# Prologue rebalanced across engines: constant loads, first weight splits, first-norm scaling and the modulation sums

A Trainium2 kernel in raw Bass, reviewed for correctness before it was run.

## The reference

~~~python
import jax, jax.numpy as jnp
from jax import lax
import numpy as np
D_MODEL = 1024
BATCH = 1
SEQ = 1024
DEPTH = 1
CHUNK = 64
RET_HEADS = 8
RET_DQK = 64
RET_DV = 128
SB_HEADS = 8
SB_DH = 64
SB_BLOCK = 128
D_FF = 4 * D_MODEL
ROPE_BASE = 10000.0
EPS = 1e-6
RET_QK = RET_HEADS * RET_DQK
RET_V = RET_HEADS * RET_DV
SB_W = SB_HEADS * SB_DH
IN_SPLITS = (RET_QK, RET_QK, RET_V, RET_V, SB_W, SB_W, SB_W, D_MODEL, D_MODEL)
D_IN = 2 * RET_QK + 2 * RET_V + 3 * SB_W + 2 * D_MODEL
kernel_name = "hybrid_retention_stickbreaking_block"
def rmsnorm(x, g):
    xf = x.astype(jnp.float32)
    y = xf * lax.rsqrt(jnp.mean(xf * xf, axis=-1, keepdims=True) + EPS)
    return y * g
def modulate(h, shift, scale):
    return h * (1.0 + scale[:, None, :]) + shift[:, None, :]
def rotary(x, pos):
    d = x.shape[-1]
    inv_freq = ROPE_BASE ** (-jnp.arange(0, d, 2, dtype=jnp.float32) / d)
    ang = pos.astype(jnp.float32)[..., None] * inv_freq
    cos = jnp.cos(ang)[:, :, None, :]
    sin = jnp.sin(ang)[:, :, None, :]
    x1, x2 = x[..., : d // 2], x[..., d // 2:]
    return jnp.concatenate([x1 * cos - x2 * sin, x1 * sin + x2 * cos], axis=-1)
def retention(q, k, v, pos):
    B, S = q.shape[0], q.shape[1]
    nc = S // CHUNK
    q = rotary(q.astype(jnp.float32), pos)
    k = rotary(k.astype(jnp.float32), pos) * (RET_DQK ** -0.5)
    v = v.astype(jnp.float32)
    log_gamma = jnp.log1p(-(2.0 ** (-5.0 - jnp.arange(RET_HEADS, dtype=jnp.float32))))
    qc = q.reshape(B, nc, CHUNK, RET_HEADS, RET_DQK)
    kc = k.reshape(B, nc, CHUNK, RET_HEADS, RET_DQK)
    vc = v.reshape(B, nc, CHUNK, RET_HEADS, RET_DV)
    idx = jnp.arange(CHUNK, dtype=jnp.float32)
    intra_decay = jnp.exp(jnp.abs(idx[:, None] - idx[None, :])[None] * log_gamma[:, None, None])
    scores = jnp.einsum('bnihd,bnjhd->bnhij', qc, kc) * intra_decay
    intra = jnp.einsum('bnhij,bnjhe->bnihe', scores, vc)
    k_to_end = jnp.exp((CHUNK - 1.0 - idx)[:, None] * log_gamma[None, :])
    kv = jnp.einsum('bnjhd,jh,bnjhe->nbhde', kc, k_to_end, vc)
    chunk_decay = jnp.exp(CHUNK * log_gamma)[None, :, None, None]
    def step(state, kv_n):
        return state * chunk_decay + kv_n, state
    _, s_prev = lax.scan(step, jnp.zeros(kv.shape[1:], jnp.float32), kv)
    q_from_start = jnp.exp((idx + 1.0)[:, None] * log_gamma[None, :])
    cross = jnp.einsum('bnihd,ih,nbhde->bnihe', qc, q_from_start, s_prev)
    return (intra + cross).reshape(B, S, RET_HEADS, RET_DV)
def stick_breaking(q, k, v):
    S = q.shape[1]
    scale = SB_DH ** -0.5
    q = q.astype(jnp.float32)
    k = k.astype(jnp.float32)
    v = v.astype(jnp.float32)
    outs = []
    for blk in range(S // SB_BLOCK):
        t0 = blk * SB_BLOCK
        t1 = t0 + SB_BLOCK
        z = jnp.einsum('bthd,bshd->bhts', q[:, t0:t1], k[:, :t1]) * scale
        t_idx = t0 + jnp.arange(SB_BLOCK)
        s_idx = jnp.arange(t1)
        valid = s_idx[None, :] < t_idx[:, None]
        log_1m = jnp.where(valid, -jax.nn.softplus(z), 0.0)
        log_stick = lax.cumsum(log_1m, axis=3, reverse=True) - log_1m
        a = jnp.where(valid, jnp.exp(jax.nn.log_sigmoid(z) + log_stick), 0.0)
        outs.append(jnp.einsum('bhts,bshd->bthd', a, v[:, :t1]))
    return jnp.concatenate(outs, axis=1)
def setup_inputs(seed: int = 0) -> dict:
    key = jax.random.key(seed)
    ks = jax.random.split(key, 18)
    nrm = jax.random.normal
    f32 = jnp.float32
    x = nrm(ks[0], (BATCH, SEQ, D_MODEL), f32)
    c = nrm(ks[1], (BATCH, D_MODEL), f32)
    offset = jax.random.randint(ks[2], (BATCH, 1), 0, 256, dtype=jnp.int32) * CHUNK
    positions = (offset + jnp.arange(SEQ, dtype=jnp.int32)[None, :]).astype(jnp.int32)
    ada_w = nrm(ks[3], (DEPTH, D_MODEL, 6 * D_MODEL), f32) * D_MODEL ** -0.5
    ada_b = 0.01 * nrm(ks[4], (DEPTH, 6 * D_MODEL), f32)
    pre_mix_g = 1.0 + 0.02 * nrm(ks[5], (DEPTH, D_MODEL), f32)
    post_mix_g = 1.0 + 0.02 * nrm(ks[6], (DEPTH, D_MODEL), f32)
    pre_ffn_g = 1.0 + 0.02 * nrm(ks[7], (DEPTH, D_MODEL), f32)
    post_ffn_g = 1.0 + 0.02 * nrm(ks[8], (DEPTH, D_MODEL), f32)
    w_in = nrm(ks[9], (DEPTH, D_MODEL, D_IN), f32) * D_MODEL ** -0.5
    ret_gn_g = 1.0 + 0.02 * nrm(ks[10], (DEPTH, RET_V), f32)
    w_ret_branch = nrm(ks[11], (DEPTH, RET_V, D_MODEL), f32) * RET_V ** -0.5
    w_sb_branch = nrm(ks[12], (DEPTH, SB_W, D_MODEL), f32) * SB_W ** -0.5
    w_out = nrm(ks[13], (DEPTH, D_MODEL, D_MODEL), f32) * D_MODEL ** -0.5
    w_ff1 = nrm(ks[14], (DEPTH, D_MODEL, D_FF), f32) * D_MODEL ** -0.5
    w_ff2 = nrm(ks[15], (DEPTH, D_FF, D_MODEL), f32) * D_FF ** -0.5
    return {"x": x, "c": c, "positions": positions, "ada_w": ada_w, "ada_b": ada_b,
            "pre_mix_g": pre_mix_g, "post_mix_g": post_mix_g, "pre_ffn_g": pre_ffn_g,
            "post_ffn_g": post_ffn_g, "w_in": w_in, "ret_gn_g": ret_gn_g,
            "w_ret_branch": w_ret_branch, "w_sb_branch": w_sb_branch, "w_out": w_out,
            "w_ff1": w_ff1, "w_ff2": w_ff2}
def reference(x, c, positions, ada_w, ada_b, pre_mix_g, post_mix_g, pre_ffn_g, post_ffn_g,
              w_in, ret_gn_g, w_ret_branch, w_sb_branch, w_out, w_ff1, w_ff2):
    out_dtype = x.dtype
    B, S, _ = x.shape
    split_pts = [int(p) for p in np.cumsum(IN_SPLITS)[:-1]]
    h_res = x.astype(jnp.float32)
    for l in range(DEPTH):
        mod = jax.nn.silu(c.astype(jnp.float32)) @ ada_w[l] + ada_b[l]
        sh1, sc1, gt1, sh2, sc2, gt2 = jnp.split(mod, 6, axis=-1)
        h = modulate(rmsnorm(h_res, pre_mix_g[l]), sh1, sc1)
        proj = h @ w_in[l]
        q_r, k_r, v_r, g_r, q_s, k_s, v_s, a_r, a_s = jnp.split(proj, split_pts, axis=-1)
        ret = retention(q_r.reshape(B, S, RET_HEADS, RET_DQK),
                        k_r.reshape(B, S, RET_HEADS, RET_DQK),
                        v_r.reshape(B, S, RET_HEADS, RET_DV), positions)
        mu = jnp.mean(ret, axis=-1, keepdims=True)
        var = jnp.mean(jnp.square(ret - mu), axis=-1, keepdims=True)
        ret = (ret - mu) * lax.rsqrt(var + EPS) * ret_gn_g[l].reshape(RET_HEADS, RET_DV)
        ret = jax.nn.silu(g_r) * ret.reshape(B, S, RET_V)
        sb = stick_breaking(q_s.reshape(B, S, SB_HEADS, SB_DH),
                            k_s.reshape(B, S, SB_HEADS, SB_DH),
                            v_s.reshape(B, S, SB_HEADS, SB_DH)).reshape(B, S, SB_W)
        mixed = (jax.nn.sigmoid(a_r) * (ret @ w_ret_branch[l])
                 + jax.nn.sigmoid(a_s) * (sb @ w_sb_branch[l]))
        y = mixed @ w_out[l]
        h_res = h_res + gt1[:, None, :] * rmsnorm(y, post_mix_g[l])
        h2 = modulate(rmsnorm(h_res, pre_ffn_g[l]), sh2, sc2)
        f = jnp.square(jax.nn.relu(h2 @ w_ff1[l])) @ w_ff2[l]
        h_res = h_res + gt2[:, None, :] * rmsnorm(f, post_ffn_g[l])
    return h_res.astype(out_dtype)
_drawn_inputs = setup_inputs
def setup_inputs(seed=0):
    import zlib
    import numpy as np
    out = dict(_drawn_inputs(seed))
    spreads = {}
    factors = {'ada_b': 3.199,
     'pre_mix_g': 3.441,
     'post_mix_g': 4.805,
     'pre_ffn_g': 53.121,
     'post_ffn_g': 81.11,
     'ret_gn_g': 60.729}
    for name, (base, spread) in spreads.items():
        noise = np.random.default_rng([zlib.crc32(name.encode()), seed]).standard_normal(out[name].shape)
        drawn = base * np.exp(spread * noise) if base else spread * noise
        out[name] = __import__('jax').numpy.asarray(drawn.astype(out[name].dtype))
    for name, factor in factors.items():
        out[name] = (out[name] * factor).astype(out[name].dtype)
    return out
~~~

## The kernel before

This version passed the check below.

Parts that the change does not touch are left out, as marked.

~~~python
import math
from contextlib import ExitStack
import numpy as np
import concourse.bass as bass
from concourse import mybir
P = 128
D = 1024
S = 1024
T = S // P
KC = D // P
HALF = 512
CHUNK = 64
RET_HEADS, RET_DK, RET_DV = 8, 64, 128
SB_DH = 64
EPS = 1e-6
IN_SPLITS = (512, 512, 1024, 1024, 512, 512, 512, D, D)
PIECE = 2048
RAW = PIECE // 2
STICK_G, STICK_TILES = 2, 16
GATE_G, GATE_TILES = 2, 16
RET_G, RET_TILES = 4, 20
MERGE_G, MERGE_TILES = 4, 8
OUT_G, OUT_TILES = 8, 4
FF_G, FF_TILES = 8, 36
FF_UNITS, FF_PRODS, FF_EVS = 11, 7, 32
PC_STICK = 0
PC_GATE = PC_STICK + 3 * STICK_G
PC_RET = PC_GATE + 3 * GATE_G
PC_MERGE = PC_RET + 3 * RET_G
PC_OUT = PC_MERGE + 2 * MERGE_G
PC_FF = PC_OUT + OUT_G
PIECES = PC_FF + 4 * FF_G
TL_STICK = 1
TL_GATE = TL_STICK + STICK_G * STICK_TILES
TL_RET = TL_GATE + GATE_G * GATE_TILES
TL_MERGE = TL_RET + RET_G * RET_TILES
TL_OUT = TL_MERGE + MERGE_G * MERGE_TILES
TL_FF = TL_OUT + OUT_G * OUT_TILES
EA_STICK = 0
EA_GATE = EA_STICK + 16 * STICK_G
EA_RET = EA_GATE + 8 * GATE_G
EA_MERGE = EA_RET + 8 * RET_G
EA_OUT = EA_MERGE + 4 * MERGE_G
EA_FF = EA_OUT + OUT_TILES * OUT_G
EV_GATE = 0
EV_RET = EV_GATE + 8 * GATE_G
EV_MERGE = EV_RET + 12 * RET_G
ADA_V = 8
RAW_STICK = 0
RAW_STICK_IT = 6
RAW_GATE = RAW_STICK + STICK_G * RAW_STICK_IT
RAW_RET = RAW_GATE + 6 * GATE_G
RAW_MERGE = RAW_RET + 6 * RET_G
RAW_OUT = RAW_MERGE + 4 * MERGE_G
RAW_FF = RAW_OUT + 2 * OUT_G
C_C, C_PREMIX, C_PREFFN, C_ADAB, C_GN = 0, 8, 16, 24, 72
C_KDEC, C_ROW2, C_ROW, C_CHUNK, C_FREQ, C_END = 80, 88, 96, 104, 108, 140
MIX = [(c, slice(0, S)) for c in range(6)] + [(c, slice(th * HALF, (th + 1) * HALF)) for th in range(2) for c in (6, 7)]
UNITS = tuple(u for i in range(T) for u in ([(i, 0, i + 1, True)] if i < 4 else [(i, i - 3, i + 1, True), (i, 0, i - 3, False)]))
N_UNITS = len(UNITS)
ALL_UNITS = 4 * N_UNITS
FIRST_UNIT = tuple(k for k, u in enumerate(UNITS) if u[3])
LAST_UNIT = tuple(k for k, u in enumerate(UNITS) if u[1] == 0)
STICK_TILE = ([("q", 0, 0), ("k", 0, 0)] +
# ... lines 65 to 68 left out
TILE_AT = {t: n for n, t in enumerate(STICK_TILE)}
SLOT_FREE = {TILE_AT["k", 0, 1]: 2, TILE_AT["v", 0, 7]: 3, TILE_AT["k", 1, 1]: 4, TILE_AT["k", 2, 1]: 5, TILE_AT["v", 1, 7]: 6, TILE_AT["k", 3, 1]: 7}
LOW_AFTER = tuple(sum(t[0] in "qk" for t in STICK_TILE[:n]) for n in range(len(STICK_TILE) + 1))
STICK_BESIDE = {
    0: ((2, 0, 8), (3, 0, 8)), 1: ((4, 0, 8), (5, 0, 8)), 2: ((6, 0, 8),), 3: ((7, 0, 8), (8, 0, 8)), 4: ((9, 0, 8),),
    5: ((10, 0, 4),), 6: ((10, 4, 8),), 7: ((11, 0, 8),), 8: ((12, 0, 4),), 9: ((12, 4, 8),), 10: ((13, 0, 8),),
    12: ((14, 0, 5),), 13: ((14, 5, 8), (15, 0, 3)), 14: ((15, 3, 8),), 15: ((16, 0, 4),), 16: ((16, 4, 8),), 17: ((17, 0, 4),),
    18: ((17, 4, 8),), 19: ((18, 0, 8),), 20: ((19, 0, 8),), 21: ((20, 0, 8),), 22: ((21, 0, 8),),
    24: ((22, 0, 5),), 25: ((22, 5, 8), (23, 0, 3)), 26: ((23, 3, 8),), 27: ((24, 0, 8),), 28: ((25, 0, 8),), 29: ((26, 0, 4),),
    30: ((26, 4, 8),), 31: ((27, 0, 8),), 32: ((28, 0, 4),), 33: ((28, 4, 8),), 34: ((29, 0, 8),),
    36: ((30, 0, 5),), 37: ((30, 5, 8), (31, 0, 3)), 38: ((31, 3, 8),), 39: ((32, 0, 4),), 40: ((32, 4, 8),), 41: ((33, 0, 4),),
    42: ((33, 4, 8),), 43: ((34, 0, 4),), 44: ((34, 4, 8),), 45: ((35, 0, 4),), 46: ((35, 4, 8),)}
CHUNKS_AFTER = {1: (8, 9, 10), 2: (11, 12, 13), 3: (14, 15)}
ADA_PE = (2, 5, 8, 11, 14, 15)
ADA_RING = 3
ADA_ORDER = (1, 0, 2, 4, 3, 5)
TT = ((0, 0), (1, 0), (0, 1), (1, 1))
P1, P4, P6, P5, P7, P3, P2 = range(7)
P_FSLOT = (0, 1, 2, 0, 1, 2, 0)
P_WSLOT = (0, 1, 2, 3, 0, 1, 2)
H_ORDER = ((0, 0), (0, 1), (1, 0), (1, 1), (2, 0), (2, 1), (3, 1), (3, 0))
H_TOKENS = tuple((c, th) for th in range(2) for c in range(4))
C_FREE = (28 - FF_TILES, 32 - FF_TILES, 0, 24 - FF_TILES)
W_FREE = (2, 4, 6, 8, 12, 16, 20)
W_FREE_TOKENS = (5, 6, 7, 8, 12, 16, 20)
F_FREE = (0, 28 - FF_TILES, 32 - FF_TILES, 12, 16, 20, 24)
# ... lines 95 to 107 left out
def build_block(nc, x, wstream, ada, ada_rows, smalls, pos, ident, maskd, dprime, adab, postg, out, m1_dram, mods, x2_dram):
    f32, f32r, bf16, i32 = mybir.dt.float32, mybir.dt.float32r, mybir.dt.bfloat16, mybir.dt.int32
    ALU, ACT = mybir.AluOpType, mybir.ActivationFunctionType
    ds = bass.ds
    ctx = ExitStack()
    with ctx:
        def sem(name):
            return ctx.enter_context(nc.semaphore(name))
        def sb(name, shape, dt, c=ctx):
            return c.enter_context(nc.sbuf_tensor(name, shape, dt))
# ... lines 118 to 209 left out
        ps = ctx.enter_context(nc.psum_tensor("ps", [P, 8, HALF], f32))
# ... lines 211 to 215 left out
        def chunk_bank(u):
            return ps[:, 2 + u % 6 if u < 8 else 4 + (u - 8) % 3, :]
        def x_slot(i):
            return xs[:, (i + 4) % T, :]
        def ada_bank(v, hv):
            return px[0:1, (0, 2, 0, 0)[v] + hv, :]
        def qk_bank(t):
            return ps[:, (6, 7, 0, 1, 2, 3, 6, 7)[t], 0:256]
        def tile_bank(n):
            return ps[:, n, :] if n < 2 else ps[:, 3, :] if n % 2 == 0 else ps[:, 7, :]
        def z_bank(x, w):
            return ps[:, x % 3, 0:w]
        smalls_in, x_rows_in, c_ready = sem("smalls_in"), [sem(f"x_rows_in{n}") for n in range(6)], sem("c_ready")
        raw_full = [sem("raw_full0"), sem("raw_full1")]
        zero_set = sem("zero_set")
        w_split, stick_whi, out_whi = sem("w_split"), sem("stick_whi"), sem("out_whi")
        gemm_done = sem("gemm_done")
        ev_act, ev_dve = sem("ev_act"), sem("ev_dve")
        ada_sum, n1_sc = sem("ada_sum"), sem("n1_sc")
        ada_acc, ada_row_in = sem("ada_acc"), [sem(f"ada_row_in{n}") for n in range(ADA_RING)]
        ada_mm, ada_ev, mods_out = sem("ada_mm"), sem("ada_ev"), sem("mods_out")
        act_own, dve_own = sem("act_own"), sem("dve_own")
# ... lines 238 to 262 left out
        def _(sp):
            def load(src, slot, after):
                if after is not None:
                    sp.wait_ge(*after)
                sp.dma_start(raw[:, slot, :], src).then_inc(raw_full[slot], 16)
            xv = x.rearrange("(t p) d -> p t d", p=P)
            def x_load(n, lo, hi):
                sp.dma_start(xs[:, (lo + 4) % T:(hi + 3) % T + 1, :], xv[:, lo:hi, :]).then_inc(x_rows_in[n], 16)
            def ada_load(n, lo, hi):
                sp.dma_start(ada_s[:, lo:hi, :], ada[lo:hi, :, :].rearrange("k p n -> p k n")).then_inc(ada_in[n], 16)
            load(wstream[0, :, :], 0, None)
            load(wstream[1, :, :], 1, None)
            x_load(0, 0, 2)
            x_load(1, 2, 4)
            for n in range(ADA_V - 1):
                ada_load(n, 2 * n, 2 * n + 2)
            for n in range(ADA_V - 1, ADA_V + 1):
                ada_load(n, n + 7, n + 8)
            def piece_in(n):
                for h in range(2):
                    load(wstream[2 * n + h, :, :], h, (w_split, 4 * n + 2 * h - 2))
            def ada_rows_in(lo, hi):
                for m in range(lo, hi):
                    if m >= ADA_RING:
                        sp.wait_ge(ada_acc, m - ADA_RING + 1)
                    sp.dma_start(ada_r[:, m % ADA_RING, :], ada_rows[m, :, :]).then_inc(ada_row_in[m % ADA_RING], 16)
            piece_in(1)
            for n in range(2, 6):
# ... lines 291 to 308 left out
            def ff_second(g, b, after):
                sp.wait_ge(*after)
                sp.dma_start(w2[:, b, :], unit(g, 4 + b)).then_inc(w2_in[b], 16)
            for c in range(2):
                load(unit(0, c), c, (w_split, 4 * PC_FF - 2 + 2 * c))
            for c in range(2, 4):
                load(unit(0, c), c - 2, (ff_wlo, c - 1))
            sp.wait_ge(gemm_done, TL_FF)
            sp.dma_start(xb[:, 3, :], x.rearrange("(t p) d -> p t d", p=P)[:, 7, :]).then_inc(x_in[2], 16)
            for b in range(4):
                ff_second(0, b, (gemm_done, TL_FF))
# ... lines 320 to 328 left out
            for t in range(T):
                sp.wait_ge(fin_ready, t + 1)
                sp.dma_start(ov[:, t, :], y[:, t, :]).then_inc(out_done, 16)
            sp.wait_ge(out_done, 16 * T)
        @block.gpsimd
        def _(pool):
            def piece(n, use, slot, free):
                if free is not None:
                    pool.wait_ge(gemm_done, free)
                for h in range(2):
                    part = slice(h * RAW, (h + 1) * RAW)
                    pool.wait_ge(raw_full[h], 16 * use)
                    nc.gpsimd.tensor_tensor(w_hi[:, slot, part], raw[:, h, :], zero[:, 0:1].broadcast_to([P, RAW]), ALU.add).then_inc(w_split, 1)
                    pool.wait_ge(w_split, 4 * n + 2 * h + 1)
                    nc.gpsimd.tensor_tensor(w_lo[:, slot, part], raw[:, h, :], w_hi[:, slot, part].bitcast(f32),
                                            ALU.subtract).then_inc(w_split, 1)
            nc.gpsimd.memset(zero[:, :], 0.0).then_inc(zero_set, 1)
            pool.wait_ge(zero_set, 1)
            piece(0, 1, 0, TL_STICK)
            piece(1, 2, 1, TL_STICK)
            for n in range(2, PC_GATE + 2):
                for h in range(2):
                    part = slice(h * RAW, (h + 1) * RAW)
                    pool.wait_ge(stick_whi, 2 * (n - 2) + h + 1)
                    nc.gpsimd.tensor_tensor(w_lo[:, n % 2, part], raw[:, h, :], w_hi[:, n % 2, part].bitcast(f32),
                                            ALU.subtract).then_inc(w_split, 2)
            for j, free in ((2, 4), (3, 8), (4, 16), (5, 20)):
                piece(PC_GATE + j, RAW_GATE // 2 + j + 1, j % 2, TL_GATE + free)
            with pool.Fori(0, RET_G // 2) as g:
                for j, slot, free in ((0, 0, -4), (1, 1, 0), (2, 0, 8), (3, 1, 16), (4, 0, 20), (5, 1, 28)):
                    piece(PC_RET + 6 * g + j, RAW_RET // 2 + 6 * g + j + 1, slot,
                          TL_RET + 2 * RET_TILES * g + free)
            with pool.Fori(0, MERGE_G) as g:
# ... lines 362 to 366 left out
            for j in range(5, OUT_G):
                for h in range(2):
                    part = slice(h * RAW, (h + 1) * RAW)
                    pool.wait_ge(out_whi, 2 * (j - 5) + h + 1)
                    nc.gpsimd.tensor_tensor(w_lo[:, j % 2, part], raw[:, h, :], w_hi[:, j % 2, part].bitcast(f32),
                                            ALU.subtract).then_inc(w_split, 2)
            def add(out_, in0, in1, op):
                return nc.gpsimd.tensor_tensor(out_, in0, in1, op)
            def low(g, u, slot, src):
                pool.wait_ge(ff_whi, FF_UNITS * g + u + 1)
                add(w_lo4[:, slot, :], src, w_hi4[:, slot, :].bitcast(f32), ALU.subtract).then_inc(ff_wlo, 1)
            def ff_group(g):
                first = isinstance(g, int)
                low(g, 4 + P1, 0, b11)
                pool.wait_ge(w2_in[1], 16 * g + 16)
                pool.wait_ge(ff_wlo, FF_UNITS * g + 4 + P1 + 1)
                add(b11, b12, b11, ALU.subtract).then_inc(ff_t, 1)
                if first:
                    pool.wait_ge(x2_root, T)
                pool.wait_ge(w2_in[3], 16 * g + 16)
                pool.wait_ge(ff_t, 4 * g + 1)
                add(t2, b22, b11, ALU.subtract).then_inc(ff_t, 1)
                if not first:
                    pool.wait_ge(ff_lo, FF_PRODS * g)
                pool.wait_ge(w2_in[2], 16 * g + 16)
                pool.wait_ge(ff_t, 4 * g + 2)
                add(t4, t2, b21, ALU.subtract).then_inc(ff_t, 1)
                add(b12, b22, b12, ALU.subtract).then_inc(ff_t, 1)
# ... lines 395 to 400 left out
                for c in range(2):
                    low(g, FF_UNITS + c, c, raw[:, c, :])
                pool.wait_ge(ff_wlo, FF_UNITS * g + FF_UNITS + 2)
            for c in range(4):
                low(0, c, c, raw[:, c % 2, :])
# ... lines 406 to 417 left out
        def _(pe):
# ... lines 419 to 441 left out
                    if free(t) is not None:
                        pe.wait_ge(*free(t))
                    tile(bank(t),
                         lambda k: (xh[:, k, t * P:(t + 1) * P], xl[:, k, t * P:(t + 1) * P]),
                         lambda k: tuple(w[:, slot, k * cols:(k + 1) * cols] for w in (w_hi, w_lo)),
                         chunks, ready=ready if t == tiles[0] else None)
                    if after:
                        after(t)
            pe.sem_inc(gemm_done, 1)
            pe.wait_ge(smalls_in, 64)
            pe.wait_ge(dve_own, 1)
            def x_transposed(u):
                th, c = divmod(u, KC)
                if u in (0, 8):
                    pe.wait_ge(n1_x, 4 * (th + 1))
                if u in (6, 7):
                    pe.wait_ge(n1_split, 2 * (u - 5))
                if u >= 11:
                    pe.wait_ge(n1_split, 2 * (u - 2))
# ... lines 461 to 463 left out
                last.then_inc(n1_tr, 1)
            def ada_columns(v, rows_, vector, start, stop):
                for c in range(KC):
                    last = nc.tensor.matmul(ps[:, 0, v * KC + c:v * KC + c + 1], rows_[:, c * P:(c + 1) * P], vector,
                                            start=(start and c == 0), stop=stop, skip_group_check=True)
                return last
            def ada_slice(n):
                v, k = divmod(n, ADA_V)
                if n == 2:
                    pe.wait_ge(c_ready, 2)
                pe.wait_ge(ada_in[n // 2 if n < 15 else 8], 16)
                return ada_columns(v, ada_s[:, n, :], silu_c[:, k:k + 1], n == 2, n == 15)
            def ada_summed(v):
                pe.wait_ge(ada_sum, 6 if v == 0 else 10)
                return ada_columns(v, sg[:, v, :, :].rearrange("p h n -> p (h n)"), ones[:, 0:1], False, v == 0)
            ada_slice(2)
            for u in range(6):
                x_transposed(u)
            ada_slice(5)
            ada_summed(0)
            ada_slice(8)
            ada_slice(11)
            ada_slice(14)
            ada_summed(1)
            ada_slice(15).then_inc(ada_mm, 1)
            def passes(outp, hi, lo, r_hi_, r_lo_, start, stop):
                nc.tensor.matmul(outp, hi, r_hi_, start=start, stop=False)
                nc.tensor.matmul(outp, hi, r_lo_, start=False, stop=False)
                return nc.tensor.matmul(outp, lo, r_hi_, start=False, stop=stop)
            def scores(U):
                G, k = divmod(U, N_UNITS)
                i, b0, b1, diagonal = UNITS[k]
                w = (b1 - b0) * P
                if k in (0, 4):
# ... lines 498 to 508 left out
                if diagonal:
                    for h in range(2):
                        nc.tensor.matmul(z_bank(2 * U + h, w)[:, w - P:w], id_b[:, :], msk_b[:, :], start=False, stop=True).then_inc(z_done, 1)
            def weights_transposed(U):
                _, b0, b1, _ = UNITS[U % N_UNITS]
# ... lines 514 to 520 left out
            def times_v(U):
# ... lines 522 to 524 left out
                I = T * G + i
# ... lines 526 to 538 left out
            def stick_tile(n, k0=0, k1=KC):
# ... lines 540 to 542 left out
                if k0 == 0:
                    pe.wait_ge(w_split, 4 * piece + 4)
                    if n >= 4:
                        pe.wait_ge(*((ev_act, EA_STICK + n - 1) if STICK_TILE[n - 2][0] in "va" else (qk_low, LOW_AFTER[n - 1])))
# ... lines 547 to 556 left out
            def gate_tile(j):
                m, th = TT[j]
                pe.wait_ge(w_split, 4 * (PC_GATE + 1) + 4)
                if j < 3:
                    pe.wait_ge(sg_done, 4 * ALL_UNITS - 4 + 2 * j)
# ... lines 562 to 588 left out
            def ada_row(v):
# ... lines 590 to 592 left out
                for hv in range(2):
                    last = nc.tensor.matmul(ada_bank(v, hv), ones[:, 0:1], acc[:, v, hv, :], start=True, stop=True)
                last.then_inc(ada_mm, 1)
            for g in range(GATE_G):
                ea, ev = EA_GATE + 8 * g, EV_GATE + 8 * g
# ... lines 598 to 610 left out
            def ret_group(g, sub, it):
# ... lines 612 to 648 left out
                for i in range(T):
                    if i < T - 1:
                        pe.wait_ge(kdec_done, 8 * g + i + 1)
                        if i:
                            pe.wait_ge(state_done, 7 * g + i)
                        nc.tensor.matmul(kv_bank, qk[:, i, P:2 * P], vr[:, i, :], start=True, stop=True).then_inc(kv_done, 1)
                    g_steps(3 * i, 3 * i + 1)
                    pe.wait_ge(st_ready, 8 * g + i + 1)
# ... lines 657 to 782 left out
                        last = nc.tensor.matmul(bank, fl, wh, start=False, stop=(k == 3))
                    last.then_inc(gemm_done, 1)
            ff_group(0)
            with pe.Fori(1, FF_G - 1) as g:
                ff_group(g)
            ff_last(FF_G - 1)
        @block.scalar
        def _(act):
            own = Steps(act, act_own)
            act.dma_start(sm[:, :], smalls[:, :]).then_inc(smalls_in, 16)
            act.dma_start(pos_i[:, :], pos[:, :]).then_inc(smalls_in, 16)
            act.dma_start(id_f[:, :], ident[:, :]).then_inc(smalls_in, 16)
            act.dma_start(msk_f[:, :], maskd[:, :]).then_inc(smalls_in, 16)
            act.wait_ge(smalls_in, 64)
            nc.scalar.activation(silu_c[:, :], sm[:, C_C:C_C + KC], ACT.Sigmoid).then_inc(c_ready, 1)
            act.wait_ge(dve_own, 1)
            def square_x(i):
                if i in (0, 2) or i >= 4:
                    act.wait_ge(x_rows_in[i // 2 if i < 4 else i - 2], 16)
                own(nc.scalar.activation(sq[:, :], x_slot(i), ACT.Square, scale=D ** -0.5, accum_out=tiny[:, i:i + 1]))
            def root_x(th):
                nc.scalar.activation(tiny[:, 16 + 4 * th:20 + 4 * th], tiny[:, 4 * th:4 * th + 4], ACT.Sqrt,
                                     bias=tiny[:, 91:92]).then_inc(n1_root, 1)
            def scale_x(u):
                c = u % KC
                act.wait_ge(n1_tr, u + 1)
                nc.scalar.activation(chunk_bank(u), chunk_bank(u), ACT.Identity, bias=shift1[:, c:c + 1],
                                     scale=scale1[:, c:c + 1]).then_inc(n1_sc, 1)
            for i in range(4):
                square_x(i)
            root_x(0)
            act.wait_ge(ang_ready, 2)
            nc.scalar.activation(sinT[:, :, :], ang[:, :, :], ACT.Sin).then_inc(trig_done, 1)
            nc.scalar.activation(cosT[:, :, :], angk[:, :, :], ACT.Sin, bias=tiny[:, 90:91], scale=-1.0).then_inc(trig_done, 1)
            act.wait_ge(ada_ev, 2)
            for u in range(KC):
                scale_x(u)
                if 2 <= u < 6:
                    square_x(u + 2)
            root_x(1)
            def high(n):
                kind, at, tok = STICK_TILE[n]
                bank = tile_bank(n)
                act.wait_ge(gemm_done, TL_STICK + n + 1)
                if kind == "v":
                    nc.scalar.activation(vs[:, at, tok, :, :].rearrange("p a d -> p (a d)"), bank[:, 0:256], ACT.Copy).then_inc(ev_act, 1)
                elif kind == "a":
                    m, th = TT[tok]
                    nc.scalar.activation(m1s[:, m, th * HALF:(th + 1) * HALF], bank, ACT.Sigmoid).then_inc(ev_act, 1)
                else:
                    nc.scalar.activation(qk_hi[at % 2][:, "qk".index(kind), tok * HALF:(tok + 1) * HALF], bank, ACT.Copy,
                                         scale=SB_DH ** -0.5 if kind == "q" else 1.0).then_inc(ev_act, 1)
            def piece_high(n, h):
                act.wait_ge(raw_full[h], 16 * (n + 1))
                nc.scalar.activation(w_hi[:, n % 2, h * RAW:(h + 1) * RAW], raw[:, h, :], ACT.Copy).then_inc(stick_whi, 1)
            late = None
            high(0)
            high(1)
            for u in CHUNKS_AFTER[1]:
                scale_x(u)
            for U in range(ALL_UNITS + 3):
                if U >= 3 and (U - 3) % N_UNITS in LAST_UNIT:
                    G, k = divmod(U - 3, N_UNITS)
                    i = UNITS[k][0]
                    act.wait_ge(av_done, T * G + i + 1)
                    nc.scalar.activation(sbt_f[:, G, i * P:(i + 1) * P], px[:, 2, 0:P], ACT.Copy).then_inc(sbt_ready, 1)
                if 2 <= U < ALL_UNITS + 2:
                    _, b0, b1, _ = UNITS[(U - 2) % N_UNITS]
                    w = (b1 - b0) * P
                    act.wait_ge(at_tr, U - 1)
                    nc.scalar.activation(aT[:, :, 0:w], px[:, 0:2, 0:w], ACT.Copy).then_inc(at_ready, 1)
                if U < ALL_UNITS:
                    _, b0, b1, _ = UNITS[U % N_UNITS]
                    w = (b1 - b0) * P
                    for h in range(2):
                        z = z_bank(2 * U + h, w)
                        act.wait_ge(z_done, 2 * U + h + 1)
                        nc.scalar.activation(uu[:, U % 2, h, HALF - w:HALF], z, ACT.Sigmoid, scale=-1.0).then_inc(sg_done, 1)
                        nc.scalar.activation(sg[:, U % 2, h, 0:w], z, ACT.Sigmoid).then_inc(sg_done, 1)
                if late is not None:
                    piece_high(late, 1)
# ... lines 864 to 872 left out
            def row_out(v):
                act.wait_ge(ada_mm, 1 + v + 1)
                for hv in range(2):
                    nc.scalar.activation(acc[0:1, v, hv, :], ada_bank(v, hv), ACT.Copy).then_inc(ada_ev, 1)
                act.wait_ge(ada_ev, 2 + 2 * v + 2)
                act.dma_start(mods[v:v + 1, :], acc[0:1, v, :, :].rearrange("p a n -> p (a n)")).then_inc(mods_out, 16)
# ... lines 879 to 895 left out
            def ret_group(g, sub):
                act.dma_start(dp[:, sub, :, :], dprime[ds(g, 1), :, :, :].rearrange("a p h n -> (a p) h n")).then_inc(dp_in[sub], 16)
                tl = TL_RET + RET_TILES * g
                for i in range(T):
                    act.wait_ge(gemm_done, tl + 8 + i + 1)
                    nc.scalar.activation(vr[:, i, :], pg[:, i % 4, 0:256], ACT.Copy).then_inc(ev_act, 1)
                    act.wait_ge(qk_tr, 8 * g + i + 1)
                    nc.scalar.activation(qkT[:, i, :], px[:, i % 2, 0:256], ACT.Copy).then_inc(qkT_ready, 1)
                for i in range(T):
                    act.wait_ge(o_done, 8 * g + i + 1)
                    nc.scalar.activation(qk[:, i, :].rearrange("p (h n) -> p h n", h=2),
                                         o_banks, ACT.Copy).then_inc(o_copied, 1)
                act.wait_ge(rvar_ready, 2 * g + 2)
                nc.scalar.activation(tiny[:, 48:64], tiny[:, 32:48], ACT.Sqrt).then_inc(rroot_done, 1)
                for j in range(4):
                    act.wait_ge(gemm_done, tl + 16 + j + 1)
# ... lines 912 to 914 left out
                for u in range(4):
                    th, h = divmod(u, 2)
                    act.wait_ge(r_gated, 4 * g + u + 1)
                    nc.scalar.activation(r_hi[:, ds(2 * g + h, 1), th * HALF:(th + 1) * HALF].rearrange("p a n -> p (a n)"),
                                         wide[:, u % 2, :], ACT.Copy).then_inc(r_hi_done, 1)
            with act.Fori(0, RET_G // 2) as it:
                for sub in range(2):
# ... lines 922 to 930 left out
            for u, (c, cols) in enumerate(MIX):
                act.wait_ge(gl_mm, 2 + (12 if u < 6 else 14 if u < 8 else 16))
                nc.scalar.activation(a_hi[:, c, cols], m1[:, c, cols], ACT.Copy).then_inc(mix_hi, 1)
            act.wait_ge(gemm_done, TL_OUT)
            xv = x.rearrange("(t p) d -> p t d", p=P)
# ... lines 936 to 941 left out
            def root_mean_square(src, mean, root, sem, squares=scratch):
                own(nc.scalar.activation(squares, src, ACT.Square, scale=D ** -0.5, accum_out=mean))
                nc.scalar.activation(root, mean, ACT.Sqrt, bias=tiny[:, 91:92]).then_inc(sem, 1)
            def square_y(t):
                act.wait_ge(ev_act, EA_OUT + (16 if t < 4 else 29 + t - 4))
# ... lines 947 to 951 left out
            def scale_h2(u):
                c = u % KC
                act.wait_ge(n2_tr, u + 1)
                nc.scalar.activation(px[:, u % 4, :], px[:, u % 4, :], ACT.Identity, bias=shift2[:, c:c + 1],
                                     scale=scale2[:, c:c + 1]).then_inc(n2_sc, 1)
            def out_high(j, h):
                act.wait_ge(raw_full[h], 16 * (RAW_OUT // 2 + j + 1))
                act.wait_ge(gemm_done, TL_OUT + OUT_TILES * (j - 1))
                nc.scalar.activation(w_hi[:, j % 2, h * RAW:(h + 1) * RAW], raw[:, h, :], ACT.Copy).then_inc(out_whi, 1)
            def ff_high(c):
                act.wait_ge(raw_full[c % 2], 16 * (RAW_FF // 2 + c // 2 + 1))
                act.wait_ge(gemm_done, TL_FF - 4 if c < 2 else TL_FF)
                nc.scalar.activation(w_hi4[:, c, :], raw[:, c % 2, :], ACT.Copy).then_inc(ff_whi, 1)
            act.wait_ge(cols_ready, 1)
            for e in range(OUT_TILES * OUT_G):
# ... lines 967 to 969 left out
                if e % 16 == 0:
                    act.wait_ge(mix_lo, 6 if e == 0 else 10)
                nc.scalar.activation(y[:, 4 * (e // 16) + q, p * 256:(p + 1) * 256], pg[:, e % 4, 0:256], ACT.Copy).then_inc(ev_act, 1)
                if idx == -1:
                    act.wait_ge(gtg_ready, 1)
# ... lines 975 to 1001 left out
            def w_high(slot, src, free, *ready):
                act.wait_ge(*ready)
                act.wait_ge(gemm_done, free)
                nc.scalar.activation(w_hi4[:, slot, :], src, ACT.Copy).then_inc(ff_whi, 1)
            def w_first(g, c):
                w_high(c, raw[:, c % 2, :], TL_FF + FF_TILES * g + C_FREE[c], raw_full[c % 2], 16 * (RAW_FF // 2 + c // 2 + 1) + 32 * g)
# ... lines 1008 to 1014 left out
            def ff_group(g):
# ... lines 1016 to 1019 left out
                def f_high(i, src, *ready):
                    act.wait_ge(*ready)
                    act.wait_ge(gemm_done, tl + F_FREE[i])
                    nc.scalar.activation(f_hi[:, P_FSLOT[i], :, :], src, ACT.Copy).then_inc(ff_hi, 1)
                if not first:
                    w_first(g, 2)
# ... lines 1026 to 1060 left out
            def ff_last(g):
                tl = TL_FF + FF_TILES * g
                def f_high(dst, src, free, sq):
                    act.wait_ge(ff_sq, 8 * g + sq)
                    act.wait_ge(gemm_done, free)
                    nc.scalar.activation(dst, src, ACT.Copy).then_inc(ff_hi, 1)
                w_first(g, 2)
                w_first(g, 3)
# ... lines 1069 to 1095 left out
        @block.vector
        def _(dve):
            own = Steps(dve, dve_own)
            V = nc.vector
            dve.sem_inc(gl_mm, 2)
            V.memset(ones[:, :], 1.0)
            V.memset(tiny[:, 90:91], math.pi / 2)
            V.memset(tiny[:, 91:92], EPS)
            own(V.memset(uu[:, :, :, HALF:HALF + 1], 1.0))
            dve.wait_ge(smalls_in, 64)
            V.tensor_copy(id_b[:, :], id_f[:, :])
            own(V.tensor_copy(msk_b[:, :], msk_f[:, :]))
            own(V.tensor_copy(pos_f[:, :], pos_i[:, :]))
            dve.wait_ge(c_ready, 1)
            V.tensor_tensor(silu_c[:, :], silu_c[:, :], sm[:, C_C:C_C + KC], ALU.mult).then_inc(c_ready, 1)
            dve.wait_ge(c_ready, 2)
            for i in range(T):
                last = V.tensor_scalar(ang[:, i, :], sm[:, C_FREQ:C_FREQ + 32], pos_f[:, i:i + 1], None, ALU.mult)
            own(last)
            big = 1.5 * 2.0 ** 23
            own(V.tensor_scalar(angk[:, :, :], ang[:, :, :], 1.0 / (2 * math.pi), big, ALU.mult, ALU.add))
            own(V.tensor_scalar(angk[:, :, :], angk[:, :, :], big, None, ALU.subtract))
            rest = 2 * math.pi
            for bits in (6, 15, 24, 40):
                part = math.floor(rest * 2.0 ** bits) / 2.0 ** bits if bits < 40 else float(np.float32(rest))
                rest -= part
                own(V.scalar_tensor_tensor(ang[:, :, :], angk[:, :, :], -part, ang[:, :, :], ALU.mult, ALU.add))
            pi = float(np.nextafter(np.float32(math.pi), np.float32(0)))
            V.tensor_scalar(ang[:, :, :], ang[:, :, :], pi, -pi, ALU.min, ALU.max).then_inc(ang_ready, 1)
            dve.wait_ge(ang_ready, 1)
            V.scalar_tensor_tensor(angk[:, :, :], ang[:, :, :], -1.0, ang[:, :, :], ALU.mult, ALU.max).then_inc(ang_ready, 1)
            def norm_x(th):
                dve.wait_ge(n1_root, th + 1)
                a = 4 * th
                own(V.reciprocal(tiny[:, 24 + a:28 + a], tiny[:, 16 + a:20 + a]))
                for i in range(a, a + 4):
                    V.tensor_scalar(x_slot(i), x_slot(i), tiny[:, 24 + i:25 + i], None, ALU.mult).then_inc(n1_x, 1)
            done = 0
            for n in range(2 * ADA_V):
                if n in ADA_PE:
                    continue
                v, k = divmod(n, ADA_V)
                sums = sg[:, v, :, :].rearrange("p h n -> p (h n)")
                dve.wait_ge(ada_in[n // 2], 16)
                if k == 0 or n == 9:
                    last = V.tensor_scalar(sums, ada_s[:, n, :], silu_c[:, k:k + 1], None, ALU.mult)
                else:
                    dve.wait_ge(ada_sum, done)
                    last = V.scalar_tensor_tensor(sums, ada_s[:, n, :], silu_c[:, k:k + 1], sums, ALU.mult, ALU.add)
                last.then_inc(ada_sum, 1)
                done += 1
                if n == 1:
                    norm_x(0)
            dve.wait_ge(ada_mm, 1)
            own(V.tensor_tensor(scale1[:, :], ps[:, 0, 0:KC], sm[:, C_ADAB + 8:C_ADAB + 16], ALU.add))
            V.scalar_tensor_tensor(scale1[:, :], scale1[:, :], 1.0, sm[:, C_PREMIX:C_PREMIX + KC], ALU.add, ALU.mult).then_inc(ada_ev, 1)
            V.tensor_tensor(shift1[:, :], ps[:, 0, KC:2 * KC], sm[:, C_ADAB:C_ADAB + 8], ALU.add).then_inc(ada_ev, 1)
            def split_x(u):
                th, c = divmod(u, KC)
                cols = slice(th * HALF, (th + 1) * HALF)
                dve.wait_ge(n1_sc, u + 1)
                V.tensor_copy(a_hi[:, c, cols], chunk_bank(u)).then_inc(n1_split, 1)
                dve.wait_ge(n1_split, 2 * u + 1)
                V.tensor_tensor(a_lo[:, c, cols], chunk_bank(u), a_hi[:, c, cols].bitcast(f32), ALU.subtract).then_inc(n1_split, 1)
            for u in range(KC):
                split_x(u)
            norm_x(1)
            def low(n):
                kind, at, tok = STICK_TILE[n]
                m, cols = "qk".index(kind), slice(tok * HALF, (tok + 1) * HALF)
                dve.wait_ge(ev_act, EA_STICK + n + 1)
                V.scalar_tensor_tensor(qk_lo[at % 2][:, m, cols], tile_bank(n), 1.0 if m else SB_DH ** -0.5,
                                       qk_hi[at % 2][:, m, cols].bitcast(f32), ALU.mult, ALU.subtract).then_inc(qk_low, 1)
            low(0)
            low(1)
            for u in CHUNKS_AFTER[1]:
                split_x(u)
            pads = 0
            for U in range(ALL_UNITS):
# ... lines 1175 to 1191 left out
                dve.wait_ge(sg_done, 4 * U + 4)
                V.tensor_tensor(sg[:, slot, :, 0:w], sg[:, slot, :, 0:w], uu[:, slot, :, HALF - w + 1:HALF + 1], ALU.mult).then_inc(a_done, 1)
                for n, _, k1 in STICK_BESIDE.get(U, ()):
                    if k1 == KC and STICK_TILE[n][0] in "qk":
# ... lines 1196 to 1350 left out
            own(V.scalar_tensor_tensor(scale2[:, :], scale2[:, :], 1.0, sm[:, C_PREFFN:C_PREFFN + KC], ALU.add, ALU.mult))
            V.tensor_tensor(shift2[:, :], shift2[:, :], sm[:, C_ADAB + 24:C_ADAB + 32], ALU.add).then_inc(cols_ready, 1)
            dve.wait_ge(m1_in, 16)
            with dve.Fori(0, MERGE_G - 1) as g:
# ... lines 1355 to 1513 left out
def kernel(x, c, positions, ada_w, ada_b, pre_mix_g, post_mix_g, pre_ffn_g, post_ffn_g,
# ... lines 1515 to 1517 left out
    A = lambda a: np.asarray(a)
# ... lines 1519 to 1542 left out
    args = [nc.dram_tensor(k, v.shape, mybir.dt.from_np(v.dtype), kind="ExternalInput").ap() for k, v in ins.items()]
    args.append(nc.dram_tensor("out", (S, D), mybir.dt.float32, kind="ExternalOutput").ap())
    for name, shape in (("m1_dram", (P, KC, S)), ("mods", (4, D)), ("x2_dram", (P, T, D))):
        args.append(nc.dram_tensor(name, shape, mybir.dt.float32).ap())
# ... lines 1547 to 1550 left out
~~~

## The change

The change shortens the start of the block by redistributing work between engines. The small constants and positions move to the head of the SP queue, with the identity and mask under a semaphore of their own. ScalarE makes the high parts of the first two weight pieces, so GpSimd only subtracts, and it also scales the first four token tiles by their reciprocal norms. VectorE takes all but one of the eight slices of each of the first two modulation vectors, leaving slices 2 and 10 to TensorE.

~~~diff
--- before.py
+++ after.py
@@ -78,9 +78,9 @@
     30: ((26, 4, 8),), 31: ((27, 0, 8),), 32: ((28, 0, 4),), 33: ((28, 4, 8),), 34: ((29, 0, 8),),
     36: ((30, 0, 5),), 37: ((30, 5, 8), (31, 0, 3)), 38: ((31, 3, 8),), 39: ((32, 0, 4),), 40: ((32, 4, 8),), 41: ((33, 0, 4),),
     42: ((33, 4, 8),), 43: ((34, 0, 4),), 44: ((34, 4, 8),), 45: ((35, 0, 4),), 46: ((35, 4, 8),)}
 CHUNKS_AFTER = {1: (8, 9, 10), 2: (11, 12, 13), 3: (14, 15)}
-ADA_PE = (2, 5, 8, 11, 14, 15)
+ADA_PE = (2, 10)
 ADA_RING = 3
 ADA_ORDER = (1, 0, 2, 4, 3, 5)
 TT = ((0, 0), (1, 0), (0, 1), (1, 1))
 P1, P4, P6, P5, P7, P3, P2 = range(7)
@@ -224,9 +224,9 @@
         def tile_bank(n):
             return ps[:, n, :] if n < 2 else ps[:, 3, :] if n % 2 == 0 else ps[:, 7, :]
         def z_bank(x, w):
             return ps[:, x % 3, 0:w]
-        smalls_in, x_rows_in, c_ready = sem("smalls_in"), [sem(f"x_rows_in{n}") for n in range(6)], sem("c_ready")
+        smalls_in, masks_in, n1_recip, x_rows_in, c_ready = sem("smalls_in"), sem("masks_in"), sem("n1_recip"), [sem(f"x_rows_in{n}") for n in range(6)], sem("c_ready")
         raw_full = [sem("raw_full0"), sem("raw_full1")]
         zero_set = sem("zero_set")
         w_split, stick_whi, out_whi = sem("w_split"), sem("stick_whi"), sem("out_whi")
         gemm_done = sem("gemm_done")
@@ -269,8 +269,10 @@
             def x_load(n, lo, hi):
                 sp.dma_start(xs[:, (lo + 4) % T:(hi + 3) % T + 1, :], xv[:, lo:hi, :]).then_inc(x_rows_in[n], 16)
             def ada_load(n, lo, hi):
                 sp.dma_start(ada_s[:, lo:hi, :], ada[lo:hi, :, :].rearrange("k p n -> p k n")).then_inc(ada_in[n], 16)
+            sp.dma_start(sm[:, :], smalls[:, :]).then_inc(smalls_in, 16)
+            sp.dma_start(pos_i[:, :], pos[:, :]).then_inc(smalls_in, 16)
             load(wstream[0, :, :], 0, None)
             load(wstream[1, :, :], 1, None)
             x_load(0, 0, 2)
             x_load(1, 2, 4)
@@ -343,14 +345,12 @@
                     nc.gpsimd.tensor_tensor(w_lo[:, slot, part], raw[:, h, :], w_hi[:, slot, part].bitcast(f32),
                                             ALU.subtract).then_inc(w_split, 1)
             nc.gpsimd.memset(zero[:, :], 0.0).then_inc(zero_set, 1)
             pool.wait_ge(zero_set, 1)
-            piece(0, 1, 0, TL_STICK)
-            piece(1, 2, 1, TL_STICK)
-            for n in range(2, PC_GATE + 2):
+            for n in range(PC_GATE + 2):
                 for h in range(2):
                     part = slice(h * RAW, (h + 1) * RAW)
-                    pool.wait_ge(stick_whi, 2 * (n - 2) + h + 1)
+                    pool.wait_ge(stick_whi, 2 * n + h + 1)
                     nc.gpsimd.tensor_tensor(w_lo[:, n % 2, part], raw[:, h, :], w_hi[:, n % 2, part].bitcast(f32),
                                             ALU.subtract).then_inc(w_split, 2)
             for j, free in ((2, 4), (3, 8), (4, 16), (5, 20)):
                 piece(PC_GATE + j, RAW_GATE // 2 + j + 1, j % 2, TL_GATE + free)
@@ -447,9 +447,9 @@
                          chunks, ready=ready if t == tiles[0] else None)
                     if after:
                         after(t)
             pe.sem_inc(gemm_done, 1)
-            pe.wait_ge(smalls_in, 64)
+            pe.wait_ge(masks_in, 32)
             pe.wait_ge(dve_own, 1)
             def x_transposed(u):
                 th, c = divmod(u, KC)
                 if u in (0, 8):
@@ -471,22 +471,18 @@
                 v, k = divmod(n, ADA_V)
                 if n == 2:
                     pe.wait_ge(c_ready, 2)
                 pe.wait_ge(ada_in[n // 2 if n < 15 else 8], 16)
-                return ada_columns(v, ada_s[:, n, :], silu_c[:, k:k + 1], n == 2, n == 15)
+                return ada_columns(v, ada_s[:, n, :], silu_c[:, k:k + 1], n == 2, False)
             def ada_summed(v):
-                pe.wait_ge(ada_sum, 6 if v == 0 else 10)
-                return ada_columns(v, sg[:, v, :, :].rearrange("p h n -> p (h n)"), ones[:, 0:1], False, v == 0)
+                pe.wait_ge(ada_sum, 7 if v == 0 else 14)
+                return ada_columns(v, sg[:, v, :, :].rearrange("p h n -> p (h n)"), ones[:, 0:1], False, True)
             ada_slice(2)
             for u in range(6):
                 x_transposed(u)
-            ada_slice(5)
             ada_summed(0)
-            ada_slice(8)
-            ada_slice(11)
-            ada_slice(14)
-            ada_summed(1)
-            ada_slice(15).then_inc(ada_mm, 1)
+            ada_slice(10)
+            ada_summed(1).then_inc(ada_mm, 1)
             def passes(outp, hi, lo, r_hi_, r_lo_, start, stop):
                 nc.tensor.matmul(outp, hi, r_hi_, start=start, stop=False)
                 nc.tensor.matmul(outp, hi, r_lo_, start=False, stop=False)
                 return nc.tensor.matmul(outp, lo, r_hi_, start=False, stop=stop)
@@ -788,15 +784,18 @@
             ff_last(FF_G - 1)
         @block.scalar
         def _(act):
             own = Steps(act, act_own)
-            act.dma_start(sm[:, :], smalls[:, :]).then_inc(smalls_in, 16)
-            act.dma_start(pos_i[:, :], pos[:, :]).then_inc(smalls_in, 16)
-            act.dma_start(id_f[:, :], ident[:, :]).then_inc(smalls_in, 16)
-            act.dma_start(msk_f[:, :], maskd[:, :]).then_inc(smalls_in, 16)
-            act.wait_ge(smalls_in, 64)
+            act.dma_start(id_f[:, :], ident[:, :]).then_inc(masks_in, 16)
+            act.dma_start(msk_f[:, :], maskd[:, :]).then_inc(masks_in, 16)
+            act.wait_ge(smalls_in, 32)
             nc.scalar.activation(silu_c[:, :], sm[:, C_C:C_C + KC], ACT.Sigmoid).then_inc(c_ready, 1)
             act.wait_ge(dve_own, 1)
+            def piece_high(n, h):
+                act.wait_ge(raw_full[h], 16 * (n + 1))
+                nc.scalar.activation(w_hi[:, n % 2, h * RAW:(h + 1) * RAW], raw[:, h, :], ACT.Copy).then_inc(stick_whi, 1)
+            piece_high(0, 0)
+            piece_high(0, 1)
             def square_x(i):
                 if i in (0, 2) or i >= 4:
                     act.wait_ge(x_rows_in[i // 2 if i < 4 else i - 2], 16)
                 own(nc.scalar.activation(sq[:, :], x_slot(i), ACT.Square, scale=D ** -0.5, accum_out=tiny[:, i:i + 1]))
@@ -810,11 +809,16 @@
                                      scale=scale1[:, c:c + 1]).then_inc(n1_sc, 1)
             for i in range(4):
                 square_x(i)
             root_x(0)
+            act.wait_ge(n1_recip, 1)
+            for i in range(4):
+                nc.scalar.activation(x_slot(i), x_slot(i), ACT.Copy, scale=tiny[:, 24 + i:25 + i]).then_inc(n1_x, 1)
             act.wait_ge(ang_ready, 2)
             nc.scalar.activation(sinT[:, :, :], ang[:, :, :], ACT.Sin).then_inc(trig_done, 1)
             nc.scalar.activation(cosT[:, :, :], angk[:, :, :], ACT.Sin, bias=tiny[:, 90:91], scale=-1.0).then_inc(trig_done, 1)
+            piece_high(1, 0)
+            piece_high(1, 1)
             act.wait_ge(ada_ev, 2)
             for u in range(KC):
                 scale_x(u)
                 if 2 <= u < 6:
@@ -831,11 +835,8 @@
                     nc.scalar.activation(m1s[:, m, th * HALF:(th + 1) * HALF], bank, ACT.Sigmoid).then_inc(ev_act, 1)
                 else:
                     nc.scalar.activation(qk_hi[at % 2][:, "qk".index(kind), tok * HALF:(tok + 1) * HALF], bank, ACT.Copy,
                                          scale=SB_DH ** -0.5 if kind == "q" else 1.0).then_inc(ev_act, 1)
-            def piece_high(n, h):
-                act.wait_ge(raw_full[h], 16 * (n + 1))
-                nc.scalar.activation(w_hi[:, n % 2, h * RAW:(h + 1) * RAW], raw[:, h, :], ACT.Copy).then_inc(stick_whi, 1)
             late = None
             high(0)
             high(1)
             for u in CHUNKS_AFTER[1]:
@@ -1101,11 +1102,9 @@
             V.memset(ones[:, :], 1.0)
             V.memset(tiny[:, 90:91], math.pi / 2)
             V.memset(tiny[:, 91:92], EPS)
             own(V.memset(uu[:, :, :, HALF:HALF + 1], 1.0))
-            dve.wait_ge(smalls_in, 64)
-            V.tensor_copy(id_b[:, :], id_f[:, :])
-            own(V.tensor_copy(msk_b[:, :], msk_f[:, :]))
+            dve.wait_ge(smalls_in, 32)
             own(V.tensor_copy(pos_f[:, :], pos_i[:, :]))
             dve.wait_ge(c_ready, 1)
             V.tensor_tensor(silu_c[:, :], silu_c[:, :], sm[:, C_C:C_C + KC], ALU.mult).then_inc(c_ready, 1)
             dve.wait_ge(c_ready, 2)
@@ -1123,30 +1122,30 @@
             pi = float(np.nextafter(np.float32(math.pi), np.float32(0)))
             V.tensor_scalar(ang[:, :, :], ang[:, :, :], pi, -pi, ALU.min, ALU.max).then_inc(ang_ready, 1)
             dve.wait_ge(ang_ready, 1)
             V.scalar_tensor_tensor(angk[:, :, :], ang[:, :, :], -1.0, ang[:, :, :], ALU.mult, ALU.max).then_inc(ang_ready, 1)
-            def norm_x(th):
+            dve.wait_ge(masks_in, 32)
+            V.tensor_copy(id_b[:, :], id_f[:, :])
+            own(V.tensor_copy(msk_b[:, :], msk_f[:, :]))
+            def recip_x(th):
                 dve.wait_ge(n1_root, th + 1)
-                a = 4 * th
-                own(V.reciprocal(tiny[:, 24 + a:28 + a], tiny[:, 16 + a:20 + a]))
-                for i in range(a, a + 4):
-                    V.tensor_scalar(x_slot(i), x_slot(i), tiny[:, 24 + i:25 + i], None, ALU.mult).then_inc(n1_x, 1)
+                V.reciprocal(tiny[:, 24 + 4 * th:28 + 4 * th], tiny[:, 16 + 4 * th:20 + 4 * th]).then_inc(n1_recip, 1)
             done = 0
             for n in range(2 * ADA_V):
                 if n in ADA_PE:
                     continue
                 v, k = divmod(n, ADA_V)
                 sums = sg[:, v, :, :].rearrange("p h n -> p (h n)")
-                dve.wait_ge(ada_in[n // 2], 16)
-                if k == 0 or n == 9:
+                dve.wait_ge(ada_in[n // 2 if n < 15 else 8], 16)
+                if k == 0:
                     last = V.tensor_scalar(sums, ada_s[:, n, :], silu_c[:, k:k + 1], None, ALU.mult)
                 else:
                     dve.wait_ge(ada_sum, done)
                     last = V.scalar_tensor_tensor(sums, ada_s[:, n, :], silu_c[:, k:k + 1], sums, ALU.mult, ALU.add)
                 last.then_inc(ada_sum, 1)
                 done += 1
                 if n == 1:
-                    norm_x(0)
+                    recip_x(0)
             dve.wait_ge(ada_mm, 1)
             own(V.tensor_tensor(scale1[:, :], ps[:, 0, 0:KC], sm[:, C_ADAB + 8:C_ADAB + 16], ALU.add))
             V.scalar_tensor_tensor(scale1[:, :], scale1[:, :], 1.0, sm[:, C_PREMIX:C_PREMIX + KC], ALU.add, ALU.mult).then_inc(ada_ev, 1)
             V.tensor_tensor(shift1[:, :], ps[:, 0, KC:2 * KC], sm[:, C_ADAB:C_ADAB + 8], ALU.add).then_inc(ada_ev, 1)
@@ -1158,9 +1157,12 @@
                 dve.wait_ge(n1_split, 2 * u + 1)
                 V.tensor_tensor(a_lo[:, c, cols], chunk_bank(u), a_hi[:, c, cols].bitcast(f32), ALU.subtract).then_inc(n1_split, 1)
             for u in range(KC):
                 split_x(u)
-            norm_x(1)
+            recip_x(1)
+            dve.wait_ge(n1_recip, 2)
+            for i in range(4, T):
+                V.tensor_scalar(x_slot(i), x_slot(i), tiny[:, 24 + i:25 + i], None, ALU.mult).then_inc(n1_x, 1)
             def low(n):
                 kind, at, tok = STICK_TILE[n]
                 m, cols = "qk".index(kind), slice(tok * HALF, (tok + 1) * HALF)
                 dve.wait_ge(ev_act, EA_STICK + n + 1)
~~~

## The check

The check is the build for the chip, then a run in the instruction-level simulator with its race detector on. The run must end, and the outputs must be finite and agree with the reference within bounds. The ways it can end:

A. it passes
B. a data race: two accesses to the same memory (SBUF, PSUM or DRAM) that nothing orders, a PSUM bank conflict among them
C. a semaphore race: a wait that different increments can meet, or an increment or clear that is not ordered with a wait and can change what the wait sees
D. deadlock or hang: instructions wait on each other for ever, whether the build finds the cycle, the simulator stops, or the run times out
E. NaN or inf turns up in an output or on the way
F. wrong values: finite, but they differ from the reference by more than the check allows
G. a read of memory that was never written or still holds another tile's data, or an access out of bounds
H. the build refuses the kernel: no space, an operand or instruction that the hardware rules do not allow, or a check of the builder such as low-precision accumulation
I. the chip stops the program with an error

## The review, before the run

**Weight pieces 0 and 1.**
- ScalarE's `piece_high(0, h)` and `piece_high(1, h)` wait `raw_full[h]` at 16 and 32. They bring `stick_whi` to 1, 2, 3, 4, and piece 2 then gives 5 and 6.
- GpSimd now waits `2 * n + h + 1`, which matches for n = 0..7.
- `w_split` gains 2 per half, so it is still 4 per piece. SP's `4 * n + 2 * h - 2` is 2 and 4 for piece 1, and each value means that the low part of that half is done.
- Refilling `raw` is ordered after ScalarE's read through `stick_whi`, GpSimd and `w_split`. TensorE's `4 * piece + 4` covers both `w_hi` and `w_lo`.
- The dropped `gemm_done` wait for `TL_STICK` (1) was met by TensorE's opening `sem_inc`, so it protected nothing.
- Later `piece()` calls start at n = 8 with `w_split` at 32, so their odd waits are unchanged.

**Hang hunt.**
- ScalarE needs `raw_full` at 16 and the first x rows, both loaded by SP without waits. It then issues `root_x(0)` and waits `n1_recip` at 1.
- VectorE reaches `recip_x(0)` after `c_ready`, `masks_in` and `ada_in[0]`. None of these needs ScalarE beyond the early sigmoid and the mask DMAs it issues first.
- `piece_high(1, h)` needs SP's `piece_in(1)`, which needs only GpSimd's piece 0. All the `ada_load` calls precede it without waits.
- TensorE needs `n1_x` at 4 before `ada_summed`. ScalarE supplies it before it waits `ada_ev`. No cycle was found.

**First norm.**
- `n1_x` now has two incrementing engines. ScalarE gives 1..4.
- VectorE's four come after `split_x(0..7)`, which needs `n1_sc` and so `n1_tr`. TensorE has therefore passed its wait at 4, and the two sets cannot be exchanged.
- In `tiny`, columns 24:28 go from VectorE to ScalarE through `n1_recip` 1. Columns 28:32 are guarded by `dve.wait_ge(n1_recip, 2)`.
- The in-place write of `x_slot(i)` follows the square's read, which `own` has waited out.
- `ACT.Copy` with a `[P, 1]` `scale` is an ordinary pointer scale operand. The arithmetic is the same fp32 multiply as before.

**Modulation sums.**
- With `ADA_PE = (2, 10)`, VectorE does 0, 1, 3..7 (seven) and then 8, 9, 11..15 (seven). The waits of 7 and 14 match.
- The first slice of each vector is now k = 0 in both, so dropping `n == 9` is right.
- Slice 14 is in `ada_in[7]` and slice 15 in `ada_in[8]`. The new index expression gives both.
- In PSUM bank 0, slice 2 clears the bank's bits at c = 0 and fills columns 0..7, and `ada_summed(0)` adds. Slice 10 finds clear bits in columns 8..15 and overwrites, then `ada_summed(1)` adds. The Trainium skill's PSUM page describes exactly this: one `first_mm` in the bank, with later groups on disjoint columns.
- The x transposes between use banks 2..7.
- `ada_mm` is raised by the last matmul, after TensorE waited for all fourteen sums. Reuse of `ada_s` and `sg` after it remains ordered.

**Constants.**
- `smalls_in` totals 32 and `masks_in` totals 32. Every wait shown uses the full count.
- `id_b` and `msk_b` are now written later on VectorE, but before `recip_x(0)`. TensorE's `n1_x` wait reaches them through `n1_recip` and ScalarE, well before `scores`.
- `ones`, `EPS` and the pi/2 bias are still covered by `dve_own` at 1.

**Least trusted place.** The constants' semaphore in unseen code deserves the least trust. A remaining wait for `smalls_in` at 64 would hang, and an absolute `dve_own` count (two `own` steps were removed) could. All the shown waits were updated, and the other `dve_own` waits shown use 1. The two extra semaphores should fit. Next is the builder's acceptance of `ACT.Copy` with a tensor scale.

Chances: A 88%, B 3%, C 2%, D 3%, E 0.5%, F 1%, G 1%, H 1%, I 0.5%.

Forecast: A

## The result

The version passed the check. It also gave the right result on a Trainium2 chip.

## An earlier try

An earlier version of this change failed with a data race:

~~~text
RaceCondition: Single-core race (core 0)
READ(ada_s) without proper synchronization with prior op WRITE(ada_s) that updates ada_in8 to 16, but this READ only waited on ada_in8 >= 0. The prior op is SDMA packets on HWDGE queue of SP (qSPDynamicHW) engines 0,1,2,3,4,5,6,7,8,9,10,11,12,13,14,15 (#14 on engine 0).
Prior Instruction I-66 :  SP DMACopy out=[dt.float32@ada_s_set+15360:[[16384, 128], [1, 1024]]] in=[dt.float32@ada_set+1966080:[[1024, 128], [1, 1024]]] queue=qSPDynamicHW mode=Copy oob_is_err=True cce_op=AluOpType.bypass single_packet=False ant_dge_precooked=True  update:S[ada_in8]+=16
Current Instruction I-10613 : DVE TensorScalarPtr wait:S[ada_sum]>=13 out=[dt.float32@sg_set+1024:[[2048, 128], [1, 1024]]] in=[dt.float32@ada_s_set+15360:[[16384, 128], [1, 1024]], dt.float32@silu_c_set+7:[[8, 128], [1, 1]], dt.float32@sg_set+1024:[[2048, 128], [1, 1024]]] op0=AluOpType.mult reverse0=False op1=AluOpType.add reverse1=False apply_transpose=False is_tensor_scalar_addr=False is_scalar_tensor_tensor=True is_tensor_tensor_scan=False negate_second_output=False  update:S[ada_sum]++1
~~~

From that version to this one:

~~~diff
--- before.py
+++ after.py
@@ -1129,19 +1129,19 @@
             def recip_x(th):
                 dve.wait_ge(n1_root, th + 1)
                 V.reciprocal(tiny[:, 24 + 4 * th:28 + 4 * th], tiny[:, 16 + 4 * th:20 + 4 * th]).then_inc(n1_recip, 1)
             done = 0
             for n in range(2 * ADA_V):
                 if n in ADA_PE:
                     continue
                 v, k = divmod(n, ADA_V)
                 sums = sg[:, v, :, :].rearrange("p h n -> p (h n)")
-                dve.wait_ge(ada_in[n // 2], 16)
+                dve.wait_ge(ada_in[n // 2 if n < 15 else 8], 16)
                 if k == 0:
                     last = V.tensor_scalar(sums, ada_s[:, n, :], silu_c[:, k:k + 1], None, ALU.mult)
                 else:
                     dve.wait_ge(ada_sum, done)
                     last = V.scalar_tensor_tensor(sums, ada_s[:, n, :], silu_c[:, k:k + 1], sums, ALU.mult, ALU.add)
                 last.then_inc(ada_sum, 1)
                 done += 1
                 if n == 1:
                     recip_x(0)
~~~

## Which parts matter

Each of these was run through the same check:

- the change without its part at lines 273 to 451 (from `load(wstream[0, :, :], 0, None)`) of the kernel before: deadlocked ("DeadlockException: Deadlock detected! / simulate(): machine quiescent with 7 timeline(s) still parked — deadlock: /   core 0 I-10547: parked on SemWait { wait: SyncWait { sync_type: semaphore, id: 100, ant_name: Some("smalls_in"), wait_mode: sem_ge_imm, wait_value: Some(32), wait_reg: None }, receive_overhead_ns: 7 }")

## Why

**Slice 15.** The earlier try decides this place. `ada_load(n, 2 * n, 2 * n + 2)` for n = 0..6 puts slices 0..13 under `ada_in[0]`..`ada_in[6]`. The next loop, `ada_load(n, n + 7, n + 8)`, puts slice 14 under `ada_in[7]` and slice 15 under `ada_in[8]`. The rule `n // 2` therefore fails only at n = 15, where it names semaphore 7.

The kernel before kept 14 and 15 in `ADA_PE`, so VectorE never met that case. TensorE's wait already carried `n // 2 if n < 15 else 8`. When VectorE took slice 15 with the old rule, the race detector reported that the read of `ada_s` "only waited on ada_in8 >= 0". The reported instruction waits `ada_sum` at 13. That is the value of `done` at n = 15: seven sums for the first vector, then 8, 9, 11, 12, 13 and 14. The present version uses TensorE's index expression on VectorE and passes.

**Counts of sums.** Without 2 and 10, VectorE makes seven sums per vector, so `pe.wait_ge(ada_sum, 7 if v == 0 else 14)` waits for complete sums. The old values 6 and 10 would have let TensorE read `sg` before the last additions (not run). The initialising case is now `k == 0` for both vectors, because slice 8 is on VectorE and slice 9 is no longer first.

**PSUM bank 0.** Among the matmuls of `ada_slice` and `ada_summed`, only slice 2's pass a true `start`, and only at c = 0. Its 128 output rows cover all four quadrants, so the bits of the whole bank are cleared once. Slice 10 then finds clear bits in columns 8..15 and overwrites, and `ada_summed(1)` adds. This is the first of the two idioms for shared banks on the Trainium skill's PSUM page. A second `start` at slice 10 would have cleared the bits of columns 0..7. That would harm only a later accumulation into those columns, and none follows here (not run).

**Constants.** `smalls_in` now comes from two SP loads (32) and `masks_in` from two ScalarE loads (32). The run without the part at lines 273 to 451 keeps ScalarE's two DMAs on `masks_in` and drops SP's loads.
- In code order, `act.wait_ge(smalls_in, 32)` comes after only those two DMAs, and VectorE's wait comes after memsets.
- Nothing shown would then raise `smalls_in`, so this is a missing increment and not a cycle.
- The tool names a wait for 32 on `smalls_in`. It does not name the engine.

**First weight pieces.** ScalarE raises `stick_whi` to 4 for pieces 0 and 1, and GpSimd waits `2 * n + h + 1`. Each subtraction adds 2 to `w_split`, so a piece still totals 4, as SP and TensorE expect. The old offset `2 * (n - 2)` would let piece 2 start its subtraction at `stick_whi` 1, a value that piece 0 already gives (not run). The left-out run restores the old GpSimd code and TensorE's wait for `smalls_in` at 64 as well, but it stopped on `smalls_in` first, so it does not test this.

**First norm.** `root_x(0)` precedes `act.wait_ge(n1_recip, 1)` on ScalarE, and `recip_x(0)` follows `n1_root` on VectorE, so each side meets the other in order. ScalarE's four `n1_x` increments come before VectorE's. VectorE's follow `split_x(0)` to `split_x(7)`, which need `n1_sc`. `dve.wait_ge(n1_recip, 2)` orders the second reciprocal before its readers. Without it, the `tensor_scalar` would read a `[P, 1]` scalar just written on its own engine with no wait, a case that the Trainium skill's VectorE page reports, for a `tensor_reduce` result, as read stale on trn2 (not run).

**Not settled.** The body of `Steps` and many later waits are not printed. That no absolute count of `dve_own` there was upset rests on the pass alone.

## On a chip

A simulator pass does not by itself show that the chip orders same-engine reads and accumulates in PSUM as the model assumes; here the version also gave the right result on a Trainium2 chip. That rests on the reported chip result. No timing is shown, so whether the rebalanced start is faster is open.

## The review in hindsight

The review was right. The deciding step was "Slice 14 is in `ada_in[7]` and slice 15 in `ada_in[8]`. The new index expression gives both." That is the place where the earlier try raced, and the review's assignment agrees with the printed load loops. Its PSUM reasoning and its count of 7 and 14 also follow from the printed lines.

It named a remaining wait for `smalls_in` at 64, or an absolute `dve_own` count, in unseen code as the least trusted place. The left-out run shows how unforgiving that semaphore is: without SP's loads the kernel deadlocks on a wait for 32.

At least one step went slightly beyond the print. "which `own` has waited out" relies on the body of `Steps`, which is left out. The pass supports it.

## What to carry to other kernels

When work on a list of buffers moves between engines, re-derive the index of each buffer's semaphore from the loop that loads it, above all at an irregular end such as slices 14 and 15. A shortcut that was right for the old engine's subset can be wrong for the new one. When loads move to another queue or semaphore, total the increments again for every wait: a wait for 32 with no increment behind it is a deadlock.
